# A change to a kernel

A Trainium2 kernel in raw Bass. Each change is traced through the code before it is run; then its result is given, and at the end why.

## The inputs

From the reference program:

~~~python
D_MODEL = 1024
BATCH = 1
SEQ = 512
DEPTH = 1
CHUNK = 64
PLE_DIM = 256
POOL_WIDTH = D_MODEL // 4
POOL_GROUPS = 4
POOL_GROUP_DIM = POOL_WIDTH // POOL_GROUPS
POOL_WINDOWS = (2, 4, 8, 16)
ATTN_HEAD_DIM = 64
ATTN_HEADS = (3 * D_MODEL // 8) // ATTN_HEAD_DIM
ATTN_WIDTH = ATTN_HEADS * ATTN_HEAD_DIM
N_PREV_CHUNKS = 8
BAND_CHUNKS = N_PREV_CHUNKS + 1
REL_CLIP = 128
SSM_WIDTH = D_MODEL - POOL_WIDTH - ATTN_WIDTH
SSM_GROUP_DIM = 16
SSM_GROUPS = SSM_WIDTH // SSM_GROUP_DIM
SSM_STATE = 64
MIX_WIDTH = POOL_WIDTH + ATTN_WIDTH + SSM_WIDTH
IN_PROJ_WIDTH = POOL_WIDTH + 3 * ATTN_WIDTH + SSM_WIDTH
N_EXPERTS = 16
N_EXPERT_GROUPS = 4
EXPERTS_PER_GROUP = N_EXPERTS // N_EXPERT_GROUPS
TOP_K = 2
D_EXPERT = D_MODEL // 4
DN_ALPHA = (2 * DEPTH) ** 0.25
DN_BETA = (8 * DEPTH) ** -0.25
NORM_EPS = 1e-5
kernel_name = 'hybrid_pool_chunkattn_s5_grouped_moe'
~~~

The reference program's inputs, by name, type and shape:

~~~text
x: float32 [1, 512, 1024]
p: float32 [1, 1, 512, 256]
w_in: float32 [1, 1024, 1792]
w_out: float32 [1, 1024, 1024]
w_pool: float32 [1, 4, 64, 64]
pool_scale: float32 [1, 256]
rel_bias: float32 [1, 6, 257]
ssm_a_re: float32 [1, 24, 64]
ssm_a_im: float32 [1, 24, 64]
ssm_log_dt: float32 [1, 24]
ssm_b_re: float32 [1, 24, 64, 16]
ssm_b_im: float32 [1, 24, 64, 16]
ssm_c_re: float32 [1, 24, 16, 64]
ssm_c_im: float32 [1, 24, 16, 64]
ssm_d: float32 [1, 384]
w_glu: float32 [1, 384, 384]
b_glu: float32 [1, 384]
g_pool: float32 [1, 256]
g_attn: float32 [1, 384]
g_ssm: float32 [1, 384]
ln1_g: float32 [1, 1024]
ln1_b: float32 [1, 1024]
ln2_g: float32 [1, 1024]
ln2_b: float32 [1, 1024]
w_router: float32 [1024, 16]
router_bias: float32 [16]
w_exp_gate: float32 [1, 16, 1024, 256]
w_exp_up: float32 [1, 16, 1024, 256]
w_exp_down: float32 [1, 16, 256, 1024]
w_ple_gate: float32 [1, 1024, 1024]
w_ple_proj: float32 [1, 256, 1024]
~~~

## The kernel

This version passes the check below. Parts that the changes do not touch are left out, as marked.

~~~python
from contextlib import ExitStack
import numpy as np
import concourse.bass as bass
from concourse import mybir
F32 = mybir.dt.float32
F32R = mybir.dt.float32r
I32 = mybir.dt.int32
ALU = mybir.AluOpType
ACT = mybir.ActivationFunctionType
AX = mybir.AxisListType
P = 128
D = 1024
T = 512
NT = T // P
KD = D // P
POOL_W, ATT_W, SSM_W = 256, 384, 384
IN_W = POOL_W + 3 * ATT_W + SSM_W
HEADS, HD = 6, 64
# ... lines 19 to 21 left out
NC = T // CH
Q = G // 2
NE, DE = 16, 256
# ... lines 25 to 30 left out
KS = 6
CAP = P
OVER = 7
SLOT_TILES = NE + OVER
PAD = 4096
# ... lines 36 to 63 left out
            {0: (4, 0), 2: (4, 128), 3: (5, 0), 1: (3, 256)})
# ... lines 65 to 70 stand in the diff
PT_BANKS = (0, 6, 3)
PT_UNITS = [((0,), 0, 512), ((1, 3), 512, 512), ((2,), 1024, 256)]
def trunk(nc, io, out):
    with ExitStack() as ctx:
        def sb(name, shape, dt=F32):
            return ctx.enter_context(nc.sbuf_tensor(name, shape, dt))
# ... lines 77 to 79 left out
        RA = sb("region_a", [P, 14336])
        RB = sb("region_b", [P, 8192])
        RC = sb("region_c", [P, 9600])
        RE = sb("region_e", [P, 4096])
        RF = sb("region_f", [P, 4096])
        RG = sb("region_g", [P, 4096])
        RH = sb("region_h", [P, 7680])
        ident = sb("ident", [P, P])
        ones = sb("ones", [P, P])
# ... lines 89 to 94 stand in the diff
        ln_rs = sb("ln_rs", [P, NT, 2])
        att_mx = sb("att_mx", [P, HEADS, NT])
# ... lines 97 to 124 left out
        w_pg = RC[:, 0:8192].rearrange("p (k n) -> p k n", k=KD)
        rt = RC[:, 8192:9600]
        act_e = RC[:, 6144:7680].rearrange("p (r s n) -> p r s n", r=2, s=3)
        xT = RE[:, :].rearrange("p (k t) -> p k t", k=KD)
        hdT = RE[:, :].rearrange("p (k t) -> p k t", k=KD)
        hg = RE[:, :].rearrange("p (r n) -> p r n", r=4)
# ... lines 131 to 133 left out
        xh = RF[:, :].rearrange("p (t d) -> p t d", t=NT)
        qT = RG[:, 0:1536].rearrange("p (m t) -> p m t", m=3)
# ... lines 136 to 142 stand in the diff
        uT = RH[:, 0:1536].rearrange("p (m t) -> p m t", m=3)
        uch = RH[:, 1536:3072].rearrange("p (g c) -> p g c", g=G)
# ... lines 145 to 151 left out
        lng = RH[:, 3072:4096]
        lnb = RH[:, 4096:5120]
# ... lines 154 to 169 stand in the diff
        x_lo = over("tokens_lower", KS * P, H0 + 4 * 4096)
        act_hi = [over(f"act_upper{r}", DE, C0 + 4 * (6144 + 768 * r + 512)) for r in range(2)]
        act_lo = [over(f"act_lower{r}", DE, C0 + 4 * (7680 + DE * r)) for r in range(2)]
        bank = [ctx.enter_context(nc.psum_tensor(f"bank{i}", [P, 512], F32)) for i in range(8)]
        def dram(name, shape, dt=F32):
            return nc.dram_tensor(name, shape, dt, kind="Internal").ap()
# ... lines 176 to 196 stand in the diff
        wgt = sb("wgt", [P, 2, NT])
        S = {n: sem(n) for n in (
# ... lines 199 to 201 left out
            "kern_in kern_done rot_ready xrot_done "
# ... lines 203 to 214 stand in the diff
        eu_v = io["w_exp_up"].rearrange("e (p k) n -> e p (k n)", k=KD)
        ed_v = io["w_exp_down"].rearrange("e (p k) n -> e p (k n)", k=2)
        @block.sync
        def _(sp):
            def load(dst, src, signal):
                sp.dma_start(dst, src).then_inc(S[signal], 16)
# ... lines 221 to 227 left out
            load(w_k, w_in_v[:, :, POOL_W + ATT_W:POOL_W + 2 * ATT_W], "wqk_in")
            load(w_up, w_in_v[:, :, 0:POOL_W], "wup_in")
# ... lines 230 to 235 stand in the diff
            sp.wait_ge(S["pe_x"], 1)
            load(rcnt, io["rcnt"], "rc_in")
# ... lines 238 to 255 left out
            load(xh, io["x"].rearrange("(t p) d -> p t d", p=P), "xh_in")
# ... lines 257 to 264 stand in the diff
            load(lnb, io["ln"][1:2, :].partition_broadcast(P), "ln_in")
            sp.wait_ge(S["sq_added"], 5)
            def load_expert(b, e, first=False):
# ... lines 268 to 281 stand in the diff
            load(lnb2, io["ln"][3:4, :].partition_broadcast(P), "ln2_in")
            for e in range(NE - 4):
                sp.wait_ge(S["pe_gu"], e + 1)
                sp.dma_start(ebuf[e % 4][:, 0:2048], eg_v[e + 4]).then_inc(S[f"e_in{e % 4}"], 16)
                sp.dma_start(ebuf[e % 4][:, 2048:4096], eu_v[e + 4]).then_inc(S[f"e_in{e % 4}"], 16)
                if e >= 1:
                    sp.wait_ge(S["pe_dn"], e)
# ... lines 289 to 297 stand in the diff
                        e = sp.value_load(over_i[0:1, bass.ds(o + 1, 1)], min_val=0, max_val=NE - 1)
                        sp.wait_ge(S["o_col"], o + 1)
                        sp.dma_start(ebuf[0][:, 0:2048], eg_v[bass.ds(e, 1)].rearrange("o p n -> p (o n)")).then_inc(S["o_in"], 16)
                        sp.dma_start(ebuf[0][:, 2048:4096], eu_v[bass.ds(e, 1)].rearrange("o p n -> p (o n)")).then_inc(S["o_in"], 16)
                        sp.dma_start(ebuf[0][:, 4096:6144], ed_v[bass.ds(e, 1)].rearrange("o p n -> p (o n)")).then_inc(S["o_in"], 16)
# ... lines 303 to 312 stand in the diff
            sp.wait_ge(S["out_st"], 16 * NT)
        @block.gpsimd
        def _(gp):
            n = [0]
            def link(ins):
                n[0] += 1
                ins.then_inc(S["gp_step"], 1)
                gp.wait_ge(S["gp_step"], n[0])
# ... lines 321 to 323 left out
            link(g.affine_select(out=ident[:], in_=ident[:], compare_op=ALU.not_equal, fill=1.0, base=0,
                                 pattern=[[-1, P]], channel_multiplier=1))
# ... lines 326 to 334 stand in the diff
            gp.wait_ge(S["const_set"], 1)
# ... lines 336 to 342 stand in the diff
            link(g.memset(rot[:, 1, :, 0:1], 0.0))
# ... lines 344 to 382 left out
            g.tensor_tensor(a, a, plT, ALU.subtract).then_inc(S["pool_ready"], 1)
            def add_squares(i, group, r):
                gp.wait_ge(S["sq_done"], (2, 3, 5, 7, 8)[i])
                g.tensor_tensor(ssum[group], ssum[group], sq2[:, r, :], ALU.add).then_inc(S["sq_added"], 1)
# ... lines 387 to 393 left out
            add_squares(1, 1, 1)
# ... lines 395 to 431 stand in the diff
            with gp.If(n_over > 0):
                with gp.Fori(0, OVER) as o:
# ... lines 434 to 443 stand in the diff
        @block.scalar
        def _(ac):
            a = nc.scalar
            n = [0]
            def link(ins):
                n[0] += 1
                ins.then_inc(S["act_step"], 1)
                ac.wait_ge(S["act_step"], n[0])
# ... lines 452 to 535 left out
            def y_copy(m):
                ac.wait_ge(S["pe_y"], m + 1)
                a.activation(y_ch[:, 8 * m:8 * m + 8, :], bank[Y_BANKS[m]][:].rearrange("p (g c) -> p g c", g=8),
                             ACT.Copy).then_inc(S["y_evac"], 1)
# ... lines 540 to 573 left out
            a.activation(sq2[:, 0, :], bank[PM_BANKS[1]][:], ACT.Square, scale=vec[:, V_PS + 1:V_PS + 2]).then_inc(S["sq_done"], 1)
            pv_copy(0, ssum[2])
            ac.wait_ge(S["sq_added"], 2)
# ... lines 577 to 582 stand in the diff
                             scale=[1.0 / POOL_W, 1.0 / SSM_W, 1.0 / ATT_W][g]).then_inc(S["rms_sqrt"], 1)
            def hT_copy(t):
                for u in range(2):
# ... lines 586 to 591 stand in the diff
                    ac.wait_ge(S["ple_done"], k - 1)
                elif k == 0:
                    ac.wait_ge(S["sq_added"], 5)
                a.activation(ple_t[:, (k % 2) * 512:(k % 2) * 512 + 512], bank[PG_AT[k % 2]][:], ACT.Sigmoid).then_inc(S["ple_sig"], 1)
            for t in range(NT):
                ac.wait_ge(S["z_ready"], t + 1)
# ... lines 598 to 608 stand in the diff
                a.activation(hgT[:, r, 0:2, :], bank[B_TOK[0]][:, 0:2 * P].rearrange("p (k s) -> p k s", k=2), ACT.Copy)
                a.activation(x_hi[r][:, 0:2 * P], bank[B_TOK[0]][:, 2 * P:4 * P], ACT.Copy).then_inc(S["hgT_evac"], 1)
                a.activation(x_hi[r][:, 2 * P:6 * P], bank[B_TOK[1]][:], ACT.Copy).then_inc(S["hgT_evac"], 1)
            def gate_up_upper(b, loads):
                ac.wait_ge(S[f"e_in{b}"], 48 * loads)
                for c in range(KS // 2):
                    at = (KD - KS + 2 * c) * DE
                    a.activation(gu_hi[:].rearrange("p (u n) -> p u n", u=2)[:, :, 2 * c * DE:2 * (c + 1) * DE],
# ... lines 617 to 632 stand in the diff
                b = e % 4
                ac.wait_ge(S["pe_dn"], e + 1)
# ... lines 635 to 650 stand in the diff
# ... lines 651 to 676 left out
        def _(pe):
# ... lines 678 to 856 left out
            def turn_h(t):
                pe.wait_ge(S["h_ready"], t + 1)
                for u in range(2):
                    if t:
                        pe.wait_ge(S["hT_evac"], 2 * t - 1 + u)
                    elif u == 0:
                        pe.wait_ge(S["rms_sqrt"], 3)
# ... lines 864 to 911 stand in the diff
# ... lines 912 to 938 left out
            def turn_act(r):
# ... lines 940 to 952 stand in the diff
                for half in range(2):
                    for k in range(2):
                        last = mm(bank[B_DN[half]][:], act_e[:, r, 2, k * P:(k + 1) * P], w[:, k, half * 512:half * 512 + 512],
                                  start=(k == 0), stop=(k == 1))
                return last
# ... lines 958 to 960 left out
            def expert(e, b, loads, first=False, last=False):
# ... lines 962 to 969 left out
                if not first:
# ... lines 971 to 973 left out
                    else:
                        pe.wait_ge(S["ye_evac"], 2 * e - 2)
                    pe.wait_ge(S["dn_lo_set"], e)
# ... lines 977 to 985 stand in the diff
                for b in range(4):
                    expert(4 * blk + b, b, blk + 1)
# ... lines 988 to 997 stand in the diff
                        pe.wait_ge(S["o_hg"], 16 * (o + 1))
# ... lines 999 to 1007 left out
        def _(dv):
# ... lines 1009 to 1011 left out
            def link(ins):
                n[0] += 1
                ins.then_inc(S["dve_step"], 1)
                dv.wait_ge(S["dve_step"], n[0])
# ... lines 1016 to 1178 left out
            for m in range(3):
                dv.wait_ge(S["glu_sig"], m + 1)
# ... lines 1181 to 1186 stand in the diff
            def normalise_rows(t, signal, sqrt_signal, count):
                link(v.reciprocal(ln_rs[:, t, 1:2], ln_rs[:, t, 0:1]))
# ... lines 1189 to 1194 stand in the diff
                    dv.wait_ge(S["pe_wo"], 2 * t + half_ + 1)
                    cols = slice(half_ * 512, half_ * 512 + 512)
# ... lines 1197 to 1200 left out
                    last.then_inc(S["wo_read"], 1)
                    dv.wait_ge(S["wo_read"], 2 * t + half_ + 1)
                    link(v.bn_stats(ln_st[:, t, 6 * half_:6 * half_ + 6], xh[:, t, cols]))
# ... lines 1204 to 1209 stand in the diff
                dv.wait_ge(S["pe_pp"], k + 1)
                if half_ == 0:
                    dv.wait_ge(S["pe_hT"], 2 * t + 2)
                    dv.wait_ge(S[f"h_out{t}"], 16)
                cols = slice(half_ * 512, half_ * 512 + 512)
# ... lines 1215 to 1221 stand in the diff
            b_s = view(1).rearrange("p (t e) -> p t e", t=NT)
            pairs = rt[:, 128:128 + NT * EG * 6].rearrange("p (t g c) -> p t g c", t=NT, g=EG)
# ... lines 1224 to 1228 left out
            wsum = rt[:, 280:284]
            msk = view(5).rearrange("p (t e) -> p t e", t=NT)
            tie = view(6).rearrange("p (t e) -> p t e", t=NT)
            sel = [view(7).rearrange("p (t e) -> p t e", t=NT), view(8).rearrange("p (t e) -> p t e", t=NT)]
# ... lines 1233 to 1240 stand in the diff
            link(tt(pairs[:, :, :, 0:3], bg[:, :, :, 0:3], bg[:, :, :, 1:4], ALU.add))
# ... lines 1242 to 1265 left out
                    link(tt(msk, msk, tie, ALU.add))
# ... lines 1267 to 1274 stand in the diff
            link(v.tensor_copy(cnt, bank[B_COUNT][:, NT * NE:(NT + 1) * NE]))
# ... lines 1276 to 1296 left out
            ov = rt[:, 960:968]
            link(tt(le, cum.unsqueeze(1).broadcast_to([P, OVER, NE]), io_o[:].unsqueeze(2).broadcast_to([P, OVER, NE]), ALU.is_le))
# ... lines 1299 to 1310 stand in the diff
                if not isinstance(e, int) or e >= 2:
                    dv.wait_ge(S["pe_aT"], e - 1)
                tt(act_e[:, r, 1, :], act_e[:, r, 0, :], bank[B_GU[r]][:, DE:2 * DE], ALU.mult).then_inc(S["a_ready"], 1)
            def gate_up_lower(e, b):
# ... lines 1315 to 1321 left out
                for c in range(KS // 2):
                    dv.wait_ge(S["gu_hi_set"], KS // 2 * e + c + 1)
                    at = (KD - KS + 2 * c) * DE
# ... lines 1325 to 1330 left out
            def step(e, b, last=False):
                gate_times_up(e, b % 2)
# ... lines 1333 to 1339 stand in the diff
                for b in range(4):
                    step(4 * blk + b, b)
            for e in range(NE - 4, NE):
# ... lines 1343 to 1370 stand in the diff
                link(v.reciprocal(ln_rs[:, t, 1:2], ln_rs[:, t, 0:1]))
                tt(ln_mv[:, t, 0:1], ln_mv[:, t, 0:1], ln_rs[:, t, 1:2], ALU.mult).then_inc(S["rs2_ready"], 1)
# ... lines 1373 to 1429 left out
    io = {k: nc.dram_tensor("in_" + k, v.shape, mybir.dt.from_np(v.dtype), kind="ExternalInput").ap() for k, v in arrays.items()}
# ... lines 1431 to 1434 left out
~~~

## The check

Each version is built for the chip and then run in the instruction-level simulator with its race detector on. The run must end, and the outputs must be finite and agree with the reference within bounds. A version can fail by a data race, a semaphore race, a deadlock, NaN or inf, wrong values, a read of memory that it has not written, or a refusal by the build. The simulator fills memory that was never written with NaN and refuses most reads of bytes that still belong to an earlier tile. The race detector takes semaphore waits and drains, with what follows from them, as order. Queue order serves between TensorE's matmuls and transposes, except in the row-tile case below; on another engine it does not order a compute instruction's write after an earlier compute instruction's read, whatever the distance. It also counts as data races, when nothing orders them, two engines on one PSUM bank and 32-partition quadrant, reads included; two matmuls from different row tiles of one tiling mode into one bank and quadrant; and two Pool instructions in which different Q7 cores both read or both write the same 16 partitions, the cores being counted from each operand's start partition. A wait on an engine's compute instruction covers its earlier compute instructions. Most reads of SBUF or PSUM bytes last written under another tensor's name are refused, padding included.

## Change 1, to the kernel above

~~~diff
--- before.py
+++ after.py
@@ -65,6 +65,7 @@
 MIX_AT = ((0, 1), (5, 6, 7), (2, 3, 4))
 WO_AT = ((2, 1, 6), (7, 0, 3))
 PG_AT, PP_AT = (2, 7), (1, 0)
+PG_ORDER = (0, 1, 2, 4, 5, 6, 7, 3)
 B_ROUTER, B_COUNT = 6, 3
 B_TOK, B_GU, B_ACT, B_DN = (4, 5), (3, 6), (7, 0), (1, 2)
 PT_AT = {0: 0, 1: 512, 3: 896, 2: 1024}
@@ -89,6 +90,7 @@
         tri = sb("tri", [P, P])
         vec = sb("vec", [P, VEC_COLS])
         w_rt = sb("w_rt", [P, KD, NE])
+        fold = sb("fold", [P, NE])
         w_pl = sb("w_pl", [P, 2, P])
         ln_st = sb("ln_st", [P, NT, 12])
         ln_mv = sb("ln_mv", [P, NT, 2])
@@ -136,7 +138,7 @@
         kT = RG[:, 1536:3072].rearrange("p (m t) -> p m t", m=3)
         plT = RG[:, 3072:4096].rearrange("p (m t) -> p m t", m=2)
         probT = [home.rearrange("p (r n) -> p r n", r=2) for home in (RG[:, 0:2560], RA[:, 0:2560], RA[:, 2560:5120])]
-        ssum = [RG[:, 3072:3584], RG[:, 3584:4096], RA[:, 13440:13952]]
+        ssum = [RG[:, 3072:3584], RG[:, 3584:4096], RG[:, 2560:3072]]
         hT = RG[:, :].rearrange("p (k t) -> p k t", k=KD)
         hgT = RG[:, 0:2048].rearrange("p (r k s) -> p r k s", r=2, k=KD)
         y_e = [RG[:, 2048:3072], RG[:, 3072:4096], RB[:, 6144:7168], RB[:, 7168:8192]]
@@ -154,16 +156,23 @@
         lng2 = RH[:, 5120:6144]
         lnb2 = RH[:, 6144:7168]
         ple_t = RH[:, 5120:6144]
-        rtT = RH[0:NE, 6144:6144 + T]
+        rtT = RH[:, 6144:6144 + T]
         sq2 = RA[:, 9216:10240].rearrange("p (r n) -> p r n", r=2)
-        ebuf = [RA[:, 0:6144], RA[:, 6144:12288], RB[:, 0:6144], RC[:, 0:6144]]
+        ebuf = [RA[:, 0:6144], RB[:, 0:6144], RA[:, 6144:12288], RC[:, 0:6144]]
         A0, C0, H0 = start, start + 4 * (14336 + 8192), start + 4 * (14336 + 8192 + 9600 + 3 * 4096)
         G0 = H0 - 4 * 4096
         def over(name, cols, at):
             return nc.alloc_sbuf_tensor_at(name, [P, cols], F32R, offset=at)
         dn_hi = over("down_upper", 2048, A0 + 4 * 12288)
-        E0 = [A0, A0 + 4 * 6144, A0 + 4 * 14336, C0]
+        B0, R0 = A0 + 4 * 14336, C0 + 4 * 9600
+        E0 = [A0, B0, A0 + 4 * 6144, C0]
+        pg_hi = over("ple_gate_upper", KD * D, A0 + 4 * 6144)
+        pg_lo = over("ple_gate_lower", KD * D, C0)
+        H_AT = (A0 + 4 * 4096, R0, R0 + 4 * 2048, B0 + 4 * 6144)
+        h_hi = [over(f"hidden_upper{t}", D, H_AT[t]) for t in range(NT)]
+        h_lo = [over(f"hidden_lower{t}", D, H_AT[t] + 4 * D) for t in range(NT)]
         gu_lo = [over(f"gate_up_lower{b}", 2 * KD * DE, E0[b]) for b in range(4)]
+        dn_hi_last = over("down_upper_last", 2048, A0)
         dn_lo = [over(f"down_lower{b}", 2 * D, E0[b] + 4 * 4096) for b in range(4)]
         gu_hi = over("gate_up_upper", KS * 2 * DE, H0)
         x_hi = [over(f"tokens_upper{r}", KS * P, G0 + 4 * (1024 * r + (KD - KS) * P)) for r in range(2)]
@@ -176,21 +185,24 @@
         u_d = dram("u_scratch", (CH, SSM_W, NC))
         y_d = dram("y_scratch", (CH, SSM_W, NC))
         h_d = dram("h_scratch", (T, D))
-        inv_d = dram("slot_scratch", (SLOT_TILES * P, 1), I32)
-        ye_d = dram("expert_scratch", (2 * T, D))
+        inv_d = dram("slot_scratch", (SLOT_TILES * P, 2), I32)
+        ye_d = dram("expert_scratch", (T, D))
         dt_, expo, ang, turns, angr, sinf, sinh = (
             sm[:, lo:lo + w] for lo, w in ((0, 36), (36, 48), (84, 48), (132, 48), (180, 48), (228, 48), (276, 48)))
         u8 = sm[:, 324:348].rearrange("p (r q) -> p r q", r=2)
         mag8 = sm[:, 348:360]
         r_s = rt[:, 0:NT * NE]
-        r_sel = rt[:, 1024:1024 + NT * NE].rearrange("p (t e) -> p t e", t=NT)
+        r_sel = rt[:, 1024:1024 + (NT + 1) * NE].rearrange("p (t e) -> p t e", t=NT + 1)
         eps_t = sb("eps_t", [P, 1])
         io_t = sb("io_t", [P, 2 * NT], I32)
-        pad_t = sb("pad_t", [P, SLOT_TILES], I32)
+        pad_t = sb("pad_t", [P, 2 * SLOT_TILES], I32)
         slot_i = sb("slot_i", [P, 2 * NT], I32)
-        inv_t = sb("inv_t", [P, SLOT_TILES], I32)
-        tok_t = sb("tok_t", [P, SLOT_TILES], I32)
-        cur_t = sb("cur_t", [P, 2], I32)
+        pair_i = nc.alloc_sbuf_tensor_at("pair_bits", [P, 2 * NT, 2], I32, offset=H0 + 4 * 7168)
+        inv_i = nc.alloc_sbuf_tensor_at("slot_bits", [P, SLOT_TILES, 2], I32, offset=H0 + 4 * 7200)
+        pair_w = RH[:, 7168:7168 + 4 * NT].rearrange("p (t k o) -> p t k o", k=2, o=2)
+        inv_w = RH[:, 7200:7200 + 2 * SLOT_TILES].rearrange("p (e o) -> p e o", o=2)
+        cur_t = sb("cur_t", [P, 1], I32)
+        cur_w = sb("cur_w", [P, 1])
         over_i = sb("over_i", [1, 8], I32)
         e_off = sb("e_off", [P, NE])
         io_o = sb("io_o", [P, OVER])
@@ -203,12 +215,12 @@
             "u_out u_back m0_in s_ready s_moved y_evac y_out y_back yin_ready gelu_done glu_sig ssm_done "
             "pool_ready pool_mixed pe_u pe_qk pe_pool pe_v pe_bxT pe_kern pe_x pe_s pe_pt pe_pv pe_pm pe_y "
             "pe_glu s_read s_max p_exp p_norm pt_evac pv_evac sq_done sq_added pe_sq rms_sqrt x_scaled wo_read pe_wo "
-            "ang trig rt_by_token sel_ready gu_hi_set gu_lo_set z_ready ln_sqrt h_ready pe_hT hT_evac h_out0 h_out1 h_out2 h_out3 pe_rt sig_rt pe_cnt slots_ready inv_set inv_put "
-            "inv_back tok_ready pe_pg pe_pp ple_sig ple_done "
+            "ang trig rt_by_token sel_ready gu_hi_set gu_lo_set z_ready ln_sqrt h_ready pe_hT hT_evac h_out0 h_out1 h_out2 h_out3 pe_rt sig_rt pe_cnt slots_ready inv_put "
+            "inv_back over_ready ye_zero ple_hi_set ple_lo_set pe_pg pe_pp ple_sig ple_done "
             "e_in0 e_in1 e_in2 e_in3 hg_in0 hg_in1 hg_in2 hg_in3 ye_out0 ye_out1 ye_out2 ye_out3 pe_hgT hgT_evac pe_gu silu_done a_ready "
-            "pe_aT aT_evac pe_dn ye_evac moe_done "
+            "pe_aT aT_evac pe_dn ye_evac ye_last moe_done "
             "o_col o_in o_hg o_t o_te o_gu o_si o_a o_at o_ae o_dn o_ye o_out o_round aT_hi dn_hi_set dn_lo_set "
-            "yk0_in0 yk0_in1 yk0_in2 yk0_in3 yk1_in0 yk1_in1 yk1_in2 yk1_in3 z2_ready ln2_sqrt ln2_in rs2_ready var2_done xhat_done o_dve out_st").split()}
+            "y_in0 y_in1 y_in2 y_in3 z2_ready ln2_sqrt ln2_in rs2_ready var2_done xhat_done o_dve out_st").split()}
         block = ctx.enter_context(nc.Block())
         w_in_v = io["w_in"].rearrange("(p k) n -> p k n", k=KD)
         eg_v = io["w_exp_gate"].rearrange("e (p k) n -> e p (k n)", k=KD)
@@ -230,6 +242,9 @@
             load(rbias, io["rel_tab"], "rb_in")
             load(w_v, w_in_v[:, :, POOL_W + 2 * ATT_W:POOL_W + 3 * ATT_W], "wv_in")
             sp.wait_ge(S["const_set"], 1)
+            for t in range(NT):
+                sp.dma_start(ye_d[t * P:(t + 1) * P, :], RH[:, 3072:3072 + D]).then_inc(S["ye_zero"], 16)
+            sp.wait_ge(S["ye_zero"], 16 * NT)
             sp.wait_ge(S["kern_done"], 6)
             for j in range(CH):
                 sp.dma_start(m0[GD * j:GD * (j + 1), :, j:CH, :], kern[:, :, 0:CH - j, :]).then_inc(S["m0_in"], 16)
@@ -257,8 +272,12 @@
             sp.wait_ge(S["yin_ready"], 3)
             load(w_pp, io["w_ple_proj"].rearrange("(k p) n -> p k n", p=P), "wpp_in")
             load(pT, io["pT"].rearrange("(k p) t -> p k t", p=P), "wpp_in")
+            w_pg_v = io["w_ple_gate"].rearrange("(p k) n -> p k n", k=KD)
+            load(w_pg[:, 0:3], w_pg_v[:, 0:3], "wpg_in")
+            sp.wait_ge(S["pool_ready"], 1)
+            load(w_pg[:, 5:8], w_pg_v[:, 5:8], "wpg_in")
             sp.wait_ge(S["pe_pm"], 2)
-            load(w_pg, io["w_ple_gate"].rearrange("(p k) n -> p k n", k=KD), "wpg_in")
+            load(w_pg[:, 3:5], w_pg_v[:, 3:5], "wpg_in")
             sp.wait_ge(S["ssm_done"], 6)
             sp.wait_ge(S["sq_done"], 8)
             load(lng, io["ln"][0:1, :].partition_broadcast(P), "ln_in")
@@ -268,14 +287,17 @@
                 sp.dma_start(ebuf[b][:, 0:2048], eg_v[e]).then_inc(S[f"e_in{b}"], 16)
                 sp.dma_start(ebuf[b][:, 2048:4096], eu_v[e]).then_inc(S[f"e_in{b}"], 16)
                 sp.dma_start(ebuf[b][:, 4096:6144], ed_v[e]).then_inc(S[f"e_in{b}"], 16)
-            load_expert(0, 0)
-            load_expert(1, 1)
+            sp.dma_start(ebuf[0][:, 0:2048], eg_v[0]).then_inc(S["e_in0"], 16)
+            sp.dma_start(ebuf[0][:, 2048:4096], eu_v[0]).then_inc(S["e_in0"], 16)
             for t in range(NT):
                 sp.wait_ge(S["h_ready"], t + 1)
                 sp.dma_start(h_d[t * P:(t + 1) * P, :], xh[:, t, :]).then_inc(S[f"h_out{t}"], 16)
             sp.wait_ge(S["pe_wo"], 2 * NT)
+            load_expert(1, 1)
+            sp.wait_ge(S["pe_pg"], 2)
+            sp.dma_start(ebuf[0][:, 4096:6144], ed_v[0]).then_inc(S["e_in0"], 16)
+            sp.wait_ge(S["pe_pg"], 2 * NT)
             load_expert(2, 2)
-            sp.wait_ge(S["pe_pg"], 2 * NT)
             load_expert(3, 3)
             sp.wait_ge(S["ple_done"], 2 * NT)
             load(lng2, io["ln"][2:3, :].partition_broadcast(P), "ln2_in")
@@ -289,9 +311,9 @@
                     sp.dma_start(ebuf[(e - 1) % 4][:, 4096:6144], ed_v[e + 3]).then_inc(S[f"e_in{(e - 1) % 4}"], 16)
             sp.wait_ge(S["pe_dn"], NE - 4)
             sp.dma_start(ebuf[3][:, 4096:6144], ed_v[NE - 1]).then_inc(S["e_in3"], 16)
-            sp.wait_ge(S["tok_ready"], 1)
+            sp.wait_ge(S["over_ready"], 1)
             n_over = sp.value_load(over_i[0:1, 0:1], min_val=0, max_val=OVER)
-            sp.wait_ge(S["pe_dn"], NE)
+            sp.wait_ge(S["pe_dn"], NE + 1)
             with sp.If(n_over > 0):
                 with sp.Fori(0, OVER) as o:
                     with sp.If(o < n_over):
@@ -303,10 +325,8 @@
                         sp.wait_ge(S["o_out"], 16 * (o + 1))
                         sp.sem_inc(S["o_round"], 1)
             sp.wait_ge(S["moe_done"], 1)
-            yv = ye_d.rearrange("(t p k) d -> t k p d", p=P, k=2)
             for t in range(NT):
-                for k in range(2):
-                    sp.dma_start(RA[:, (2 * t + k) * D:(2 * t + k + 1) * D], yv[t, k]).then_inc(S[f"yk{k}_in{t}"], 16)
+                sp.dma_start(RA[:, t * D:(t + 1) * D], ye_d[t * P:(t + 1) * P, :]).then_inc(S[f"y_in{t}"], 16)
             for i, t in enumerate((0, 1, 2, 3)):
                 sp.wait_ge(S["o_dve"], i + 1)
                 sp.dma_start(out[t * P:(t + 1) * P, :], xh[:, t, :]).then_inc(S["out_st"], 16)
@@ -326,9 +346,12 @@
             link(g.affine_select(out=tri[:], in_=ones[:], compare_op=ALU.is_gt, fill=0.0, base=0,
                                  pattern=[[1, P]], channel_multiplier=-1))
             link(g.memset(w_pl[:], 0.0))
+            link(g.tensor_tensor(fold[:], ident[:, 0:NE], ident[:, 32:32 + NE], ALU.add))
+            link(g.tensor_tensor(fold[:], fold[:], ident[:, 64:64 + NE], ALU.add))
+            link(g.tensor_tensor(fold[:], fold[:], ident[:, 96:96 + NE], ALU.add))
             link(g.memset(m0, 0.0))
-            link(g.iota(io_t[:].rearrange("p (t k) -> p t k", k=2), pattern=[[2 * P, NT], [1, 2]], base=0, channel_multiplier=2))
-            link(g.iota(pad_t[:], pattern=[[0, SLOT_TILES]], base=PAD, channel_multiplier=0))
+            link(g.iota(io_t[:].rearrange("p (t k) -> p t k", k=2), pattern=[[P, NT], [0, 2]], base=0, channel_multiplier=1))
+            link(g.iota(pad_t[:], pattern=[[0, 2 * SLOT_TILES]], base=PAD, channel_multiplier=0))
             link(g.iota(e_off[:], pattern=[[CAP, NE]], base=0, channel_multiplier=0, allow_small_or_imprecise_dtypes=True))
             g.iota(io_o[:], pattern=[[1, OVER]], base=0, channel_multiplier=0,
                    allow_small_or_imprecise_dtypes=True).then_inc(S["const_set"], 1)
@@ -336,7 +359,7 @@
             for i in range(4):
                 h, m = i % 2, i // 2
                 gp.dma_start(w_pl[64 * h:64 * h + 64, m, 64 * h:64 * h + 64], io["w_pool"][i]).then_inc(S["wpl_in"], 16)
-            gp.dma_start(inv_d.rearrange("(p c) o -> p (c o)", p=P), pad_t[:]).then_inc(S["inv_set"], 16)
+            gp.dma_start(inv_d.rearrange("(p c) o -> p (c o)", p=P), pad_t[:]).then_inc(S["inv_put"], 16)
             gp.wait_ge(S["bx_ready"], 1)
             tmp_g = decay
             link(g.memset(rot[:, 0, :, 0:1], 1.0))
@@ -395,37 +418,44 @@
             add_squares(2, 0, 0)
             add_squares(3, 2, 1)
             add_squares(4, 2, 0)
-            gp.wait_ge(S["pe_wo"], 2 * NT)
-            link(g.memset(RE[:, :], 0.0))
             gp.wait_ge(S["slots_ready"], 1)
-            gp.wait_ge(S["inv_set"], 16)
+            gp.wait_ge(S["inv_put"], 16)
             for i in range(NT):
                 for k in range(2):
                     gp.indirect_dma_start(
                         out=inv_d, out_offset=bass.IndirectOffsetOnAxis(ap=slot_i[:, 2 * i + k:2 * i + k + 1], axis=0),
-                        in_=io_t[:, 2 * i + k:2 * i + k + 1], in_offset=None,
+                        in_=pair_i[:, 2 * i + k, :], in_offset=None,
                         bounds_check=SLOT_TILES * P - 1, oob_is_err=False).then_inc(S["inv_put"], 16)
-            gp.wait_ge(S["inv_put"], 16 * 2 * NT)
-            gp.dma_start(inv_t[:], inv_d.rearrange("(c p) o -> p (c o)", p=P), allow_slow_non_contiguous=True).then_inc(S["inv_back"], 16)
+            gp.wait_ge(S["inv_put"], 16 * (2 * NT + 1))
+            gp.dma_start(inv_i[:], inv_d.rearrange("(c p) o -> p c o", p=P), allow_slow_non_contiguous=True).then_inc(S["inv_back"], 16)
             def gather(dst, idx, signal):
                 gp.indirect_dma_start(out=dst, out_offset=None, in_=h_d,
                                       in_offset=bass.IndirectOffsetOnAxis(ap=idx, axis=0),
                                       bounds_check=T - 1, oob_is_err=False).then_inc(S[signal], 16)
             def scatter(idx, src, signal):
                 gp.indirect_dma_start(out=ye_d, out_offset=bass.IndirectOffsetOnAxis(ap=idx, axis=0),
-                                      in_=src, in_offset=None,
-                                      bounds_check=2 * T - 1, oob_is_err=False).then_inc(S[signal], 16)
-            gp.wait_ge(S["tok_ready"], 1)
+                                      in_=src, in_offset=None, compute_op=ALU.add,
+                                      bounds_check=T - 1, oob_is_err=False).then_inc(S[signal], 16)
+            gp.wait_ge(S["over_ready"], 1)
+            gp.wait_ge(S["inv_back"], 16)
+            gp.wait_ge(S["ye_zero"], 16 * NT)
             for t in range(NT):
                 gp.wait_ge(S[f"h_out{t}"], 16)
             for e in range(4):
-                gather(hg[:, e, :], tok_t[:, e:e + 1], f"hg_in{e}")
+                gp.wait_ge(S["pe_pg"], 4 if e < 2 else 6)
+                gather(hg[:, e, :], inv_i[:, e, 0:1], f"hg_in{e}")
             for e in range(NE):
                 if e + 4 < NE:
                     gp.wait_ge(S["pe_hgT"], e + 1)
-                    gather(hg[:, e % 4, :], tok_t[:, e + 4:e + 5], f"hg_in{e % 4}")
-                gp.wait_ge(S["ye_evac"], 2 * e + 2)
-                scatter(inv_t[:, e:e + 1], y_e[e % 4], f"ye_out{e % 4}")
+                    gather(hg[:, e % 4, :], inv_i[:, e + 4, 0:1], f"hg_in{e % 4}")
+                if e == NE - 1:
+                    gp.wait_ge(S["ye_last"], 1)
+                    gp.wait_ge(S["ye_evac"], 2 * e + 1)
+                else:
+                    gp.wait_ge(S["ye_evac"], 2 * e + 2)
+                if e >= 1:
+                    gp.wait_ge(S[f"ye_out{(e - 1) % 4}"], 16 * ((e - 1) // 4 + 1))
+                scatter(inv_i[:, e, 0:1], y_e[e % 4], f"ye_out{e % 4}")
             n_over = gp.value_load(over_i[0:1, 0:1], min_val=0, max_val=OVER)
             for b in range(4):
                 gp.wait_ge(S[f"ye_out{b}"], 16 * NE // 4)
@@ -434,10 +464,10 @@
                     with gp.If(o < n_over):
                         gp.wait_ge(S["o_col"], o + 1)
                         gp.sem_inc(S["o_round"], 1)
-                        gather(hg[:, 0, :], cur_t[:, 0:1], "o_hg")
+                        gather(hg[:, 0, :], cur_t[:], "o_hg")
                         gp.wait_ge(S["o_ye"], 2 * o + 2)
                         gp.sem_inc(S["o_round"], 1)
-                        scatter(cur_t[:, 1:2], y_e[0], "o_out")
+                        scatter(cur_t[:], y_e[0], "o_out")
                         gp.wait_ge(S["o_out"], 16 * (o + 1))
                         gp.sem_inc(S["o_round"], 1)
             gp.sem_inc(S["moe_done"], 1)
@@ -577,6 +607,11 @@
             pv_copy(1, sq2[:, 1, :])
             ac.wait_ge(S["sq_added"], 3)
             pv_copy(2, sq2[:, 0, :])
+            ac.wait_ge(S["wpg_in"], 48)
+            for k in PG_ORDER:
+                if k == PG_ORDER[-1]:
+                    ac.wait_ge(S["sq_added"], 5)
+                a.activation(pg_hi[:, k * D:(k + 1) * D], w_pg[:, k, :], ACT.Copy).then_inc(S["ple_hi_set"], 1)
             ac.wait_ge(S["pe_sq"], 1)
             for g in range(3):
                 a.activation(rms_r[:, g, :], bank[4][:, g * NT:(g + 1) * NT], ACT.Sqrt, bias=eps_t[:],
@@ -586,6 +621,9 @@
                     ac.wait_ge(S["pe_hT"], 2 * t + u + 1)
                     a.activation(hT[:, 4 * u:4 * u + 4, t * P:(t + 1) * P], bank[4 + u][:].rearrange("p (k t) -> p k t", k=4),
                                  ACT.Copy).then_inc(S["hT_evac"], 1)
+            def hidden_upper(t):
+                ac.wait_ge(S["hT_evac"], 2 * t + 2)
+                a.activation(h_hi[t][:].rearrange("p (k t) -> p k t", k=KD), hT[:, :, t * P:(t + 1) * P], ACT.Copy).then_inc(S["ple_hi_set"], 1)
             def ple_gate(k):
                 ac.wait_ge(S["pe_pg"], k + 1)
                 if k >= 2:
@@ -598,11 +636,19 @@
                 a.activation(ln_rs[:, t, 0:1], ln_mv[:, t, 1:2], ACT.Sqrt, bias=eps_t[:]).then_inc(S["ln_sqrt"], 1)
                 if t >= 1:
                     hT_copy(t - 1)
+                if t == 1:
+                    hidden_upper(0)
+            ac.wait_ge(S["pe_wo"], 2 * NT)
+            hidden_upper(1)
+            hidden_upper(2)
             ple_gate(0)
             hT_copy(NT - 1)
+            hidden_upper(3)
             ac.wait_ge(S["pe_rt"], 1)
-            a.activation(rtT, bank[B_ROUTER][0:NE, :], ACT.Sigmoid).then_inc(S["sig_rt"], 1)
-            for k in range(1, 2 * NT):
+            a.activation(rtT, bank[B_ROUTER][:], ACT.Copy).then_inc(S["sig_rt"], 1)
+            ac.wait_ge(S["rt_by_token"], 1)
+            a.activation(r_s, bank[B_COUNT][:, 0:NT * NE], ACT.Sigmoid).then_inc(S["sig_rt"], 1)
+            for k in range(1, 2 * NT - 1):
                 ple_gate(k)
             def hgT_copy(e, r):
                 ac.wait_ge(S["pe_hgT"], e + 1)
@@ -617,16 +663,19 @@
                                  ebuf[b][:, 0:4096].rearrange("p (u n) -> p u n", u=2)[:, :, at:at + 2 * DE], ACT.Copy).then_inc(S["gu_hi_set"], 1)
             def expert(e, b, loads, last=False):
                 r = b % 2
+                if last:
+                    ac.wait_ge(S[f"e_in{b}"], 48 * loads)
+                    ac.wait_ge(S["pe_dn"], NE - 3)
+                    a.activation(dn_hi_last[:], ebuf[b][:, 4096:6144], ACT.Copy).then_inc(S["dn_hi_set"], 1)
                 ac.wait_ge(S["pe_gu"], e + 1)
                 a.activation(act_e[:, r, 0, :], bank[B_GU[r]][:, 0:DE], ACT.Silu).then_inc(S["silu_done"], 1)
                 if not last:
                     hgT_copy(e + 1, 1 - r)
                     gate_up_upper((b + 1) % 4, loads if b < 3 else loads + 1)
                 ac.wait_ge(S["pe_aT"], e + 1)
+                a.activation(act_hi[r][:], bank[B_ACT[r]][:, 0:DE], ACT.Copy).then_inc(S["aT_hi"], 1)
                 if last:
-                    a.activation(act_e[:, r, 2, :], bank[B_ACT[r]][:, 0:DE], ACT.Copy).then_inc(S["aT_hi"], 1)
                     return
-                a.activation(act_hi[r][:], bank[B_ACT[r]][:, 0:DE], ACT.Copy).then_inc(S["aT_hi"], 1)
                 ac.wait_ge(S[f"e_in{b}"], 48 * loads)
                 a.activation(dn_hi[:], ebuf[b][:, 4096:6144], ACT.Copy).then_inc(S["dn_hi_set"], 1)
             def y_copy(e, halves):
@@ -635,16 +684,20 @@
                 if e >= 4:
                     ac.wait_ge(S[f"ye_out{b}"], 16 * (e // 4))
                 for half in halves:
-                    a.activation(y_e[b][:, half * 512:half * 512 + 512], bank[B_DN[half]][:], ACT.Copy).then_inc(S["ye_evac"], 1)
-            ac.wait_ge(S["pe_pg"], 2 * NT)
+                    a.activation(y_e[b][:, half * 512:half * 512 + 512], bank[B_DN[half]][:], ACT.Copy,
+                                 scale=inv_w[:, e, 1:2]).then_inc(S["ye_evac"], 1)
+            ac.wait_ge(S["ple_lo_set"], KD + NT)
             hgT_copy(0, 0)
-            ac.wait_ge(S["ple_done"], 2 * NT)
+            ac.wait_ge(S["pe_pp"], 2 * NT)
             gate_up_upper(0, 1)
+            ple_gate(2 * NT - 1)
             for e in range(NE):
                 expert(e, e % 4, e // 4 + 1, last=(e == NE - 1))
                 if e >= 1:
                     y_copy(e - 1, (0, 1))
-            y_copy(NE - 1, (1,))
+            ac.wait_ge(S["pe_dn"], NE + 1)
+            ac.wait_ge(S["ye_out3"], 16 * (NE // 4 - 1))
+            a.activation(y_e[3][:, 512:1024], bank[B_TOK[1]][:], ACT.Copy, scale=inv_w[:, NE - 1, 1:2]).then_inc(S["ye_evac"], 1)
             n_over = ac.value_load(over_i[0:1, 0:1], min_val=0, max_val=OVER)
             with ac.If(n_over > 0):
                 with ac.Fori(0, OVER) as o:
@@ -864,48 +917,64 @@
                     for i in range(4):
                         last = nc.tensor.transpose(bank[4 + u][:, i * P:(i + 1) * P], xh[:, t, 4 * u + i:D:KD], ident[:])
                     last.then_inc(S["pe_hT"], 1)
-            def ple(k):
+            def ple_gate(k):
+                t, half = k // 2, k % 2
+                if k >= 2:
+                    pe.wait_ge(S["ple_done"], k - 1)
+                else:
+                    pe.wait_ge(S["wo_read"], 2 * NT - 1 + k)
+                if half == 0:
+                    pe.wait_ge(S["ple_lo_set"], KD + t + 1)
+                for c in range(KD):
+                    w = slice(c * D + half * 512, c * D + half * 512 + 512)
+                    x = slice(c * P, (c + 1) * P)
+                    mm(bank[PG_AT[k % 2]][:], h_hi[t][:, x], pg_hi[:, w], start=(c == 0), stop=False)
+                    mm(bank[PG_AT[k % 2]][:], h_hi[t][:, x], pg_lo[:, w], start=False, stop=False)
+                    last = mm(bank[PG_AT[k % 2]][:], h_lo[t][:, x], pg_hi[:, w], start=False, stop=(c == KD - 1))
+                last.then_inc(S["pe_pg"], 1)
+            def ple_proj(k):
                 t, half = k // 2, k % 2
                 if k >= 2:
                     pe.wait_ge(S["ple_done"], k - 1)
                 else:
                     pe.wait_ge(S["wo_read"], 2 * NT - 1 + k)
                 cols = slice(half * 512, half * 512 + 512)
-                for c in range(KD):
-                    last = mm(bank[PG_AT[k % 2]][:], hT[:, c, t * P:(t + 1) * P], w_pg[:, c, cols], start=(c == 0), stop=(c == KD - 1))
-                last.then_inc(S["pe_pg"], 1)
                 for c in range(2):
                     last = mm(bank[PP_AT[k % 2]][:], pT[:, c, t * P:(t + 1) * P], w_pp[:, c, cols], start=(c == 0), stop=(c == 1))
                 last.then_inc(S["pe_pp"], 1)
             for t in range(1, NT):
                 out_proj(t)
                 turn_h(t - 1)
-            pe.wait_ge(S["wpg_in"], 16)
             pe.wait_ge(S["wpp_in"], 32)
-            pe.wait_ge(S["hT_evac"], 2)
-            ple(0)
+            ple_gate(0)
+            ple_proj(0)
             turn_h(NT - 1)
+            ple_proj(1)
             pe.wait_ge(S["hT_evac"], 2 * NT)
             pe.wait_ge(S["small_in"], 32)
             for k in range(KD):
-                last = mm(bank[B_ROUTER][0:NE, :], w_rt[:, k, :], hT[:, k, :], start=(k == 0), stop=(k == KD - 1))
+                at = 32 * (k % 4)
+                last = mm(bank[B_ROUTER][at:at + NE, :], w_rt[:, k, :], hT[:, k, :], start=(k < 4), stop=(k >= 4), tile_position=(0, at))
             last.then_inc(S["pe_rt"], 1)
-            ple(1)
+            ple_proj(2)
             pe.wait_ge(S["sig_rt"], 1)
             for t in range(NT):
-                last = nc.tensor.transpose(bank[B_COUNT][:, t * NE:(t + 1) * NE], rtT[:, t * P:(t + 1) * P], ident[0:NE, 0:NE])
+                last = mm(bank[B_COUNT][:, t * NE:(t + 1) * NE], rtT[:, t * P:(t + 1) * P], fold[:], start=True, stop=True)
             last.then_inc(S["rt_by_token"], 1)
-            ple(2)
-            ple(3)
+            ple_gate(1)
+            ple_gate(2)
             pe.wait_ge(S["sel_ready"], 1)
-            for t in range(NT):
-                for s in range(t + 1):
-                    mm(bank[B_COUNT][:, t * NE:(t + 1) * NE], (tri if s == t else ones)[:], r_sel[:, s, :], start=(s == 0), stop=(s == t))
-            for s in range(NT):
-                last = mm(bank[B_COUNT][:, NT * NE:(NT + 1) * NE], ones[:], r_sel[:, s, :], start=(s == 0), stop=(s == NT - 1))
+            mm(bank[B_COUNT][:, 0:(NT + 1) * NE].rearrange("p (t e) -> p t e", t=NT + 1), tri[:], r_sel, start=True, stop=False)
+            for s in range(1, NT + 1):
+                last = mm(bank[B_COUNT][:, s * NE:(NT + 1) * NE].rearrange("p (t e) -> p t e", t=NT + 1 - s), ones[:], r_sel[:, 0:NT + 1 - s, :],
+                          start=False, stop=(s == NT))
             last.then_inc(S["pe_cnt"], 1)
-            for k in range(4, 2 * NT):
-                ple(k)
+            ple_gate(3)
+            ple_proj(3)
+            for k in range(4, 2 * NT - 1):
+                ple_gate(k)
+                ple_proj(k)
+            ple_proj(2 * NT - 1)
             def turn_tokens(r):
                 for k in range(KD):
                     last = nc.tensor.transpose(bank[B_TOK[k // 4]][:, (k % 4) * P:(k % 4 + 1) * P], hg[:, r, k:D:KD], ident[:])
@@ -940,13 +1009,17 @@
                 for k in range(2):
                     last = nc.tensor.transpose(bank[B_ACT[r]][:, k * P:(k + 1) * P], act_e[:, r, 1, k:DE:2], ident[:])
                 return last
-            def down_split(b, r):
-                w_hi, w_lo = dn_hi, dn_lo[b]
+            def down_split(b, r, w_hi=dn_hi, banks=B_DN, signal=None):
+                w_lo = dn_lo[b]
                 for half in range(2):
-                    terms = [(k, x, w) for k in range(2) for x, w in ((act_hi, w_hi), (act_hi, w_lo), (act_lo, w_hi))]
+                    terms = [(k, x, w) for x, w in ((act_hi, w_hi), (act_hi, w_lo), (act_lo, w_hi)) for k in range(2)]
                     for i, (k, x, w) in enumerate(terms):
-                        last = mm(bank[B_DN[half]][:], x[r][:, k * P:(k + 1) * P], w[:, k * D + half * 512:k * D + half * 512 + 512],
+                        if signal is not None and half == 0 and i == 4:
+                            pe.wait_ge(S["aT_evac"], NE)
+                        last = mm(bank[banks[half]][:], x[r][:, k * P:(k + 1) * P], w[:, k * D + half * 512:k * D + half * 512 + 512],
                                   start=(i == 0), stop=(i == len(terms) - 1))
+                    if signal is not None:
+                        last.then_inc(S[signal], 1)
                 return last
             def down(b, r):
                 w = ebuf[b][:, 4096:6144].rearrange("p (k n) -> p k n", k=2)
@@ -977,9 +1050,8 @@
                     down_split((b - 1) % 4, 1 - r).then_inc(S["pe_dn"], 1)
                 pe.wait_ge(S["a_ready"], e + 1)
                 turn_act(r).then_inc(S["pe_aT"], 1)
-            pe.wait_ge(S["pe_pg"], 2 * NT)
             tokens_of(0, 1)
-            pe.wait_ge(S["ple_done"], 2 * NT)
+            ple_gate(2 * NT - 1)
             for e in range(4):
                 expert(e, e, 1, first=(e == 0))
             with pe.Fori(1, NE // 4 - 1) as blk:
@@ -988,10 +1060,11 @@
             for e in range(NE - 4, NE):
                 expert(e, e % 4, NE // 4, last=(e == NE - 1))
             pe.wait_ge(S["aT_hi"], NE)
-            pe.wait_ge(S["ye_evac"], 2 * NE - 2)
-            down(3, 1).then_inc(S["pe_dn"], 1)
+            pe.wait_ge(S["dn_lo_set"], NE)
+            down_split(3, 1, dn_hi_last, B_TOK, "pe_dn")
             n_over = pe.value_load(over_i[0:1, 0:1], min_val=0, max_val=OVER)
-            pe.wait_ge(S["ye_evac"], 2 * NE)
+            pe.wait_ge(S["ye_evac"], 2 * NE - 1)
+            pe.wait_ge(S["ye_last"], 1)
             with pe.If(n_over > 0):
                 with pe.Fori(0, OVER) as o:
                     with pe.If(o < n_over):
@@ -1181,6 +1254,9 @@
                 tt(sgl[:, m, :], geluT[:, m, :], sgl[:, m, :], ALU.mult).then_inc(S["ssm_done"], 1)
                 dv.wait_ge(S["ssm_done"], 2 * m + 1)
                 ts(hdT[:, 5 + m, :], sgl[:, m, :], vec[:, V_GAIN + 5 + m:V_GAIN + 6 + m], None, ALU.mult).then_inc(S["ssm_done"], 1)
+            for i, k in enumerate(PG_ORDER):
+                dv.wait_ge(S["ple_hi_set"], i + 1)
+                tt(pg_lo[:, k * D:(k + 1) * D], w_pg[:, k, :], pg_hi[:, k * D:(k + 1) * D], ALU.subtract).then_inc(S["ple_lo_set"], 1)
             dv.wait_ge(S["rms_sqrt"], 3)
             link(v.reciprocal(rms_r[:], rms_r[:]))
             dv.wait_ge(S["ln_in"], 32)
@@ -1189,6 +1265,10 @@
                 link(ts(xh[:, t, :], xh[:, t, :], ln_mv[:, t, 0:1], ln_rs[:, t, 1:2], ALU.subtract, ALU.mult))
                 link(tt(xh[:, t, :], xh[:, t, :], lng, ALU.mult))
                 tt(xh[:, t, :], xh[:, t, :], lnb, ALU.add).then_inc(S[signal], 1)
+            def hidden_lower(t):
+                dv.wait_ge(S["ple_hi_set"], KD + t + 1)
+                tt(h_lo[t][:].rearrange("p (k t) -> p k t", k=KD), hT[:, :, t * P:(t + 1) * P],
+                   h_hi[t][:].rearrange("p (k t) -> p k t", k=KD), ALU.subtract).then_inc(S["ple_lo_set"], 1)
             for t in range(NT):
                 dv.wait_ge(S["x_scaled"], t + 1)
                 for half_ in range(2):
@@ -1204,6 +1284,9 @@
                 v.bn_aggr(ln_mv[:, t, :], ln_st[:, t, :]).then_inc(S["z_ready"], 1)
                 dv.wait_ge(S["ln_sqrt"], t + 1)
                 normalise_rows(t, "h_ready", "ln_sqrt", t + 1)
+                if t == 1:
+                    hidden_lower(0)
+            hidden_lower(1)
             def ple_sum(k):
                 t, half_ = k // 2, k % 2
                 dv.wait_ge(S["ple_sig"], k + 1)
@@ -1215,7 +1298,6 @@
                 link(tt(ple_t[:, cols], ple_t[:, cols], bank[PP_AT[k % 2]][:], ALU.mult))
                 stt(xh[:, t, cols], xh[:, t, cols], ALPHA, ple_t[:, cols], ALU.mult, ALU.add).then_inc(S["ple_done"], 1)
             ple_sum(0)
-            ple_sum(1)
             W3 = [P, NT, NE]
             def view(k, n_=NT * NE):
                 return rt[:, 64 * k:64 * k + n_]
@@ -1233,8 +1315,7 @@
             slot = view(9).rearrange("p (t e) -> p t e", t=NT)
             low = view(10).rearrange("p (t e) -> p t e", t=NT)
             tc = view(11).rearrange("p (t e) -> p t e", t=NT)
-            dv.wait_ge(S["rt_by_token"], 1)
-            link(v.tensor_copy(r_s, bank[B_COUNT][:, 0:NT * NE]))
+            dv.wait_ge(S["sig_rt"], 2)
             s_v = r_s.rearrange("p (t e) -> p t e", t=NT)
             link(tt(b_s, s_v, vec[:, V_RB:V_RB + NE].unsqueeze(1).broadcast_to(W3), ALU.add))
             bg = view(1).rearrange("p (t g c) -> p t g c", t=NT, g=EG)
@@ -1267,8 +1348,12 @@
             link(tt(wsum, wgt[:, 0, :], wgt[:, 1, :], ALU.add))
             link(v.reciprocal(wsum, wsum))
             for k in range(2):
-                link(tt(wgt[:, k, :], wgt[:, k, :], wsum, ALU.mult))
-            tt(r_sel, sel[0], sel[1], ALU.add).then_inc(S["sel_ready"], 1)
+                link(tt(pair_w[:, :, k, 1], wgt[:, k, :], wsum, ALU.mult))
+            link(v.tensor_copy(pair_i[:, :, 0], io_t[:]))
+            link(v.memset(r_sel[:, NT, :], 0.0))
+            tt(r_sel[:, 0:NT, :], sel[0], sel[1], ALU.add).then_inc(S["sel_ready"], 1)
+            ple_sum(1)
+            hidden_lower(2)
             ple_sum(2)
             dv.wait_ge(S["pe_cnt"], 1)
             cnt, more, cum, base = (rt[:, 768 + 16 * k:784 + 16 * k] for k in range(4))
@@ -1299,12 +1384,11 @@
             link(v.tensor_reduce(ov[:, 1:8], le, AX.X, ALU.add))
             link(v.tensor_copy(ov[:, 0:1], cum[:, NE - 1:NE]))
             link(ts(ov[:, 1:8], ov[:, 1:8], float(NE - 1), None, ALU.min))
-            link(v.tensor_copy(over_i[:], ov[0:1, :]))
+            v.tensor_copy(over_i[:], ov[0:1, :]).then_inc(S["over_ready"], 1)
+            hidden_lower(3)
             ple_sum(3)
             ple_sum(4)
-            dv.wait_ge(S["inv_back"], 16)
-            ts(tok_t[:], inv_t[:], 1, None, ALU.arith_shift_right).then_inc(S["tok_ready"], 1)
-            for k in range(5, 2 * NT):
+            for k in range(5, 2 * NT - 1):
                 ple_sum(k)
             def gate_times_up(e, r):
                 dv.wait_ge(S["silu_done"], e + 1)
@@ -1333,7 +1417,13 @@
                 if not last:
                     gate_up_lower(e + 1, (b + 1) % 4)
                     lower_parts(e, b)
+                else:
+                    dv.wait_ge(S["dn_hi_set"], NE)
+                    tt(dn_lo[b][:], ebuf[b][:, 4096:6144], dn_hi_last[:], ALU.subtract).then_inc(S["dn_lo_set"], 1)
+                    dv.wait_ge(S["aT_hi"], NE)
+                    tt(act_lo[b % 2][:], bank[B_ACT[b % 2]][:, 0:DE], act_hi[b % 2][:], ALU.subtract).then_inc(S["aT_evac"], 1)
             gate_up_lower(0, 0)
+            ple_sum(2 * NT - 1)
             for e in range(4):
                 step(e, e)
             with dv.Fori(1, NE // 4 - 1) as blk:
@@ -1343,28 +1433,25 @@
                 step(e, e % 4, last=(e == NE - 1))
             dv.wait_ge(S["pe_dn"], NE)
             dv.wait_ge(S["ye_out3"], 16 * (NE // 4 - 1))
-            v.tensor_copy(y_e[3][:, 0:512], bank[B_DN[0]][:]).then_inc(S["ye_evac"], 1)
+            ts(y_e[3][:, 0:512], bank[B_TOK[0]][:], inv_w[:, NE - 1, 1:2], None, ALU.mult).then_inc(S["ye_last"], 1)
             n_over = dv.value_load(over_i[0:1, 0:1], min_val=0, max_val=OVER)
             dv.wait_ge(S["ye_out0"], 16 * NE // 4)
             with dv.If(n_over > 0):
                 with dv.Fori(0, OVER) as o:
                     with dv.If(o < n_over):
-                        v.tensor_copy(cur_t[:, 0:1], tok_t[:, bass.ds(o + NE, 1)])
-                        v.tensor_copy(cur_t[:, 1:2], inv_t[:, bass.ds(o + NE, 1)]).then_inc(S["o_col"], 1)
+                        v.tensor_copy(cur_t[:], inv_i[:, bass.ds(o + NE, 1), 0])
+                        v.tensor_copy(cur_w[:], inv_w[:, bass.ds(o + NE, 1), 1]).then_inc(S["o_col"], 1)
                         dv.wait_ge(S["o_si"], o + 1)
                         tt(act_e[:, 0, 1, :], act_e[:, 0, 0, :], bank[B_GU[0]][:, DE:2 * DE], ALU.mult).then_inc(S["o_a"], 1)
                         dv.wait_ge(S["o_dn"], o + 1)
-                        v.tensor_copy(y_e[0][:, 0:512], bank[B_DN[0]][:]).then_inc(S["o_ye"], 1)
-                        v.tensor_copy(y_e[0][:, 512:1024], bank[B_DN[1]][:]).then_inc(S["o_ye"], 1)
+                        ts(y_e[0][:, 0:512], bank[B_DN[0]][:], cur_w[:], None, ALU.mult).then_inc(S["o_ye"], 1)
+                        ts(y_e[0][:, 512:1024], bank[B_DN[1]][:], cur_w[:], None, ALU.mult).then_inc(S["o_ye"], 1)
                         dv.wait_ge(S["o_out"], 16 * (o + 1))
                         dv.sem_inc(S["o_round"], 1)
             dv.wait_ge(S["ln2_in"], 32)
             def combine(t):
-                for k in range(2):
-                    dv.wait_ge(S[f"yk{k}_in{t}"], 16)
-                    yk = RA[:, (2 * t + k) * D:(2 * t + k + 1) * D]
-                    link(stt(xh[:, t, :], yk, wgt[:, k, t:t + 1], xh[:, t, :], ALU.mult, ALU.add,
-                             accum_out=ln_st[:, t, 0:1] if k == 1 else None))
+                dv.wait_ge(S[f"y_in{t}"], 16)
+                link(stt(xh[:, t, :], RA[:, t * D:(t + 1) * D], 1.0, xh[:, t, :], ALU.mult, ALU.add, accum_out=ln_st[:, t, 0:1]))
                 ts(ln_mv[:, t, 0:1], ln_st[:, t, 0:1], -1.0 / D, None, ALU.mult).then_inc(S["z2_ready"], 1)
             def scale_rows(t):
                 dv.wait_ge(S["ln2_sqrt"], t + 1)
~~~

### Trace

1. Hunks in diff order.
- `PG_ORDER` and `fold` are added. `ssum[2]` moves to RG 2560:3072. `rtT` widens to 128 partitions.
- `ebuf[1]` becomes RB 0:6144 and `ebuf[2]` becomes RA 6144:12288. Overlays `pg_hi`, `pg_lo`, `h_hi`, `h_lo` and `dn_hi_last` are added.
- `inv_d` gets 2 columns and `ye_d` has T rows. `pair_i`/`pair_w` and `inv_i`/`inv_w` share bytes of RH 7168 and up. `cur_w` is added.
- Semaphores: `inv_set`, `tok_ready` and `yk*` go. `over_ready`, `ye_zero`, `ple_hi_set`, `ple_lo_set`, `ye_last` and `y_in*` come.
- SP: `ye_d` is zeroed, `w_pg` loads in three parts, expert loads move, and there is one y load per t.
- Pool: `fold`, iotas, two-word slot scatter, no memset of RE, gathers after `pe_pg`, accumulating scatters.
- ACT: upper parts, router copy and sigmoid, scaled y copies. PE: split gate, quadrant router, merged counts, split last down. DVE: lower parts, pair words, reordered sums, scaled outputs, one-term combine.

2. Gate weights. `pg_hi` covers RA 6144:14336, and chunk k=3 is RA 9216:10240, exactly `sq2`. `PG_ORDER` puts 3 last, behind `ac.wait_ge(S["sq_added"], 5)`. `pg_lo` lies on `w_pg` word for word, and each DVE subtraction waits for `ple_hi_set` i+1. PE starts at `ple_lo_set` KD+t+1 = 9, after all eight chunks. The three loads give 48, which is what ACT waits for. Occupants of RA above 10240 in left-out lines cannot be checked.

3. Hidden parts. t=0 is RA 4096:6144, t=1 is RE 0:2048, t=2 is RE 2048:4096, t=3 is RB 6144:8192. Does a load overwrite them early? `ebuf[0]` takes only 0:4096 first, and its last third waits for `pe_pg` 2, which is t=0 finished. Experts 2 and 3 wait for `pe_pg` 8. Gathers 0 and 1 wait for 4 (t=1 done), and gathers 2 and 3 for 6 (t=2 done). `hidden_upper(1)` waits for `pe_wo` 8 before overwriting `hdT`. The order holds.

4. Deadlock around the router. PE runs gate 0, proj 0, turn 3, proj 1, router, then proj 2 needing `ple_done` 1. ACT gives `ple_sig` 1 before `hT_copy(3)`, and DVE runs `ple_sum(0)` before routing. ACT then sets `sig_rt` 1, PE transposes, and ACT sets `sig_rt` 2. DVE reaches `sel_ready` without `ple_sum(1)`. PE gate 1 needs only `wo_read` 8, and gate 2 needs `ple_done` 1 and `ple_lo_set` 10. Gate 3 needs `ple_done` 2, given after `sel_ready`. Gate 4 needs `ple_lo_set` 11 and `ple_done` 3. Gate 6 needs 12, and `hidden_lower(3)` precedes `ple_sum(3)`. No cycle.

5. End of the gate. DVE does sums 5 and 6, so `ple_done` reaches 7, and PE proj 7 and gate 7 need 6. ACT does `hgT_copy(0, 0)`, waits for `pe_pp` 8, fills `gu_hi`, then does gate 7. DVE's `gate_up_lower(0, 0)` needs `hgT_evac` 2 and `gu_hi`. It proceeds.

6. Router. Four chunks start in four quadrants of bank 6 and four accumulate. A `start` clears per bank and quadrant, as the Trainium skill's PSUM page states, so the four groups do not erase each other. Rows 16:32 of each quadrant are older bank contents, and `fold` has zero rows there. Bank 6 held out-projection results under `WO_AT`, so those rows are finite.

7. Counts. One `start` with `tri` over 80 columns, then `ones` shifted by s=1..4. Block t gets tri times sel t plus all earlier blocks; block 4 gets zero plus all four. This equals the old sums.

8. Slot table count. The pad store gives 16 and eight scatters give 128, so 144 = `16 * (2 * NT + 1)`. Indices are rows of two words. The scatters wait for the pad store. Fine.

9. Who wrote the bytes that the slot scatter reads? Its source is `in_=pair_i[:, 2 * i + k, :]`, both words, under the name `pair_bits`. Word 0 comes from `v.tensor_copy(pair_i[:, :, 0], io_t[:])`. Word 1 comes from `tt(pair_w[:, :, k, 1], ...)`, and `pair_w` is `RH[:, 7168:...]`, that is `region_h`. Nothing printed writes word 1 as `pair_i`. At the first trip, i=0 and k=0, bytes H0+28676 to 28679 are read as `pair_bits` while last written under `region_h`. The check refuses such a read. Time order is good, through the links and `slots_ready`, but that does not change the name.

10. The return direction. The DMA fills `inv_i` (`slot_bits`), and ACT reads `scale=inv_w[:, e, 1:2]`, which is `region_h`. No write as `region_h` follows the DMA. This is a second read of the same kind, at e=0. By contrast `gu_lo`, `dn_lo`, `pg_lo` and `h_lo` are written and read under their own names.

11. The removed memset of RE. A padded slot has index 4096, above `T - 1`, so its row is not gathered. There are 1024 pairs in 16 × 128 slots, so at least half the slots are padding. Hg slot 0 then keeps `hidden_upper1` bytes in those rows, and `turn_tokens` reads all 128 partitions as `region_e`. With the memset those rows belonged to `region_e`. This is a third refused read, unless the simulator credits a skipped row to the destination.

12. Scatters. Each waits for the previous `ye_out`, so accumulates do not overlap, and one expert's tokens are distinct. `ye_d` is zeroed from RH 3072:4096; whether `m0` covers it lies in left-out lines. The final load waits for `moe_done`.

13. Last expert. `dn_hi_last` at RA 0:2048 waits for `pe_dn` 13, after expert 12's down product. Its outputs go to banks 4 and 5, and `pe_dn` reaches 17, matching `NE + 1`. ACT and DVE use separate banks. It closes.

14. Synchronisation and arithmetic hold on the printed lines. The slot scatter reads a weight word last written through another tensor and comes before the other two. It lies on every schedule, so a refused read is forecast there; the remaining doubt is how strictly the name rule applies to a deliberate alias.

Verdict before the run: it reads memory that it has not written, or goes out of bounds (chance of passing: 22 in 100).

### Result

The version read memory that it had not written, or went out of bounds.

~~~text
RuntimeError: Attempt to read data for sbuf tensor pair_bits_77 (id: 59) accessed memory that's potentially conflicting with
  - region_h (line 77, 
~~~

## Why change 1 failed

Another version passed the same check. Against the failing version:

~~~diff
--- before.py
+++ after.py
@@ -197,8 +197,8 @@
         io_t = sb("io_t", [P, 2 * NT], I32)
         pad_t = sb("pad_t", [P, 2 * SLOT_TILES], I32)
         slot_i = sb("slot_i", [P, 2 * NT], I32)
-        pair_i = nc.alloc_sbuf_tensor_at("pair_bits", [P, 2 * NT, 2], I32, offset=H0 + 4 * 7168)
-        inv_i = nc.alloc_sbuf_tensor_at("slot_bits", [P, SLOT_TILES, 2], I32, offset=H0 + 4 * 7200)
+        pair_i = RH[:, 7168:7168 + 4 * NT].bitcast(I32).rearrange("p (t o) -> p t o", o=2)
+        inv_i = RH[:, 7200:7200 + 2 * SLOT_TILES].bitcast(I32).rearrange("p (e o) -> p e o", o=2)
         pair_w = RH[:, 7168:7168 + 4 * NT].rearrange("p (t k o) -> p t k o", k=2, o=2)
         inv_w = RH[:, 7200:7200 + 2 * SLOT_TILES].rearrange("p (e o) -> p e o", o=2)
         cur_t = sb("cur_t", [P, 1], I32)
@@ -427,7 +427,7 @@
                         in_=pair_i[:, 2 * i + k, :], in_offset=None,
                         bounds_check=SLOT_TILES * P - 1, oob_is_err=False).then_inc(S["inv_put"], 16)
             gp.wait_ge(S["inv_put"], 16 * (2 * NT + 1))
-            gp.dma_start(inv_i[:], inv_d.rearrange("(c p) o -> p c o", p=P), allow_slow_non_contiguous=True).then_inc(S["inv_back"], 16)
+            gp.dma_start(inv_i, inv_d.rearrange("(c p) o -> p c o", p=P), allow_slow_non_contiguous=True).then_inc(S["inv_back"], 16)
             def gather(dst, idx, signal):
                 gp.indirect_dma_start(out=dst, out_offset=None, in_=h_d,
                                       in_offset=bass.IndirectOffsetOnAxis(ap=idx, axis=0),
~~~

The refused read is the source of the slot scatter, `in_=pair_i[:, 2 * i + k, :]`. It takes two words under the name `pair_bits`. DVE wrote word 0 under that name with `v.tensor_copy(pair_i[:, :, 0], io_t[:])`. Word 1, the routing weight, was written by `tt(pair_w[:, :, k, 1], ...)`, and `pair_w` is a view of `RH`, so those bytes belong to `region_h`. The first trip already reads H0+28676 to H0+28679 under the wrong name.

The deciding rule comes from the check: most reads of bytes last written under another tensor's name are refused. The message names both `pair_bits` and `region_h`.

The repair makes `pair_i` a `bitcast(I32)` view of `RH`, so every access carries the name `region_h`. It does the same for `inv_i`, whose `slot_bits` bytes ACT and DVE would have read through `inv_w`; that second refusal is likely, but not run. The changed `gp.dma_start(inv_i, ...)` only fits the new view.

The repair satisfies the name rule, and as addresses, values and waits stay the same, it changes no data. Only the checker objects: the weight writes are linked on DVE and the scatter follows `slots_ready`, whose increment is not printed. The chip was not run.

The trace in hindsight. The forecast was right. Step 9 decided it: word 1 is written through `pair_w` and read through `pair_i`, and 4 × 7168 + 4 = 28676 recounts correctly.

Step 11 is false where it says "This is a third refused read". The passing version also lacks the memset of `RE` and gathers into the same `hg`, and no read there was refused. The step's own exception left room for this.

Step 10's pair is removed by the same repair and was not run alone. The pass also settles for the checker the doubt about `m0` covering RH 3072:4096, which step 12 left to unprinted lines, and the occupants of `RA` that step 2 could not see. The counts 144, 12 and 17 hold.

To carry over. When a change packs two kinds of word into one record through overlapping allocations, check for each word which tensor's name wrote it last and which name reads the whole record. In such a record, views of one tensor with a bitcast pass where most reads through a second allocation at the same offset, of bytes last written under the first tensor's name, are refused.
